# A change to a kernel

A Trainium2 kernel in raw Bass. Each change is traced through the code before it is run; then its result is given, and at the end why.

## The inputs

From the reference program:

~~~python
D_MODEL = 2048
BATCH = 1
SEQ = 128
DEPTH = 2
DEC_BATCH = 1
DEC_SEQ = 128
PAST_LEN = 128
GRID_W = 64
D_MIX = D_MODEL
HEAD_DIM = 128
N_HEADS = (D_MIX // 2) // HEAD_DIM
N_KV_HEADS = 2
GROUP = N_HEADS // N_KV_HEADS
D_ATTN = N_HEADS * HEAD_DIM
D_KV = N_KV_HEADS * HEAD_DIM
ROPE_THETA = 10000.0
Q_BLOCK = 128
D_CONV = D_MIX // 4
CONV_WIDTH = 3
D_RWKV = D_MIX // 4
RWKV_HEAD = 64
RWKV_HEADS = D_RWKV // RWKV_HEAD
DECAY_RANK = 32
A_RANK = 32
GATE_RANK = 96
D_RWKV_IN = 3 * D_RWKV + DECAY_RANK + A_RANK + GATE_RANK
D_IN = D_ATTN + 2 * D_KV + 3 * D_CONV + D_RWKV_IN
SPLIT_IN = [D_ATTN, D_ATTN + D_KV, D_ATTN + 2 * D_KV, D_ATTN + 2 * D_KV + D_CONV,
            D_ATTN + 2 * D_KV + 2 * D_CONV, D_ATTN + 2 * D_KV + 3 * D_CONV]
SPLIT_RWKV = [D_RWKV, 2 * D_RWKV, 3 * D_RWKV, 3 * D_RWKV + DECAY_RANK,
              3 * D_RWKV + DECAY_RANK + A_RANK]
D_FF = -(-(8 * D_MODEL) // (3 * 256)) * 256
N_MOD = 6
EPS = 1e-6
GN_EPS = 64e-5
def setup_inputs(seed: int = 0) -> dict:
    key = jax.random.key(seed)
    ks = jax.random.split(key, 32)
    def nrm(i, shape, scale):
        return jax.random.normal(ks[i], shape, jnp.float32) * scale
    L, D = DEPTH, D_MODEL
    return {
        'x_prompt': nrm(0, (BATCH, SEQ, D), 1.0),
        'x_sample': nrm(1, (DEC_BATCH, DEC_SEQ, D), 1.0),
        'cache_k': nrm(2, (DEC_BATCH, L, PAST_LEN, N_KV_HEADS, HEAD_DIM), 1.0),
        'cache_v': nrm(3, (DEC_BATCH, L, PAST_LEN, N_KV_HEADS, HEAD_DIM), 1.0),
        'state_rwkv': nrm(4, (DEC_BATCH, L, 2, RWKV_HEADS, RWKV_HEAD, RWKV_HEAD), 0.1),
        'c': nrm(5, (DEC_BATCH, D), 1.0),
        'c_ctx': nrm(6, (D,), 1.0),
        'w_ada': nrm(7, (L, D, N_MOD * D), D ** -0.5),
        'b_ada': nrm(8, (L, N_MOD * D), 0.01),
        'norm_g': 1.0 + nrm(9, (L, 4, D), 0.05),
        'w_in': nrm(10, (L, D, D_IN), D ** -0.5),
        'q_norm': 1.0 + nrm(11, (L, HEAD_DIM), 0.05),
        'k_norm': 1.0 + nrm(12, (L, HEAD_DIM), 0.05),
        'conv_w': nrm(13, (L, CONV_WIDTH, D_CONV), CONV_WIDTH ** -0.5),
        'rwkv_mu': 0.5 + nrm(14, (L, D_RWKV_IN), 0.1),
        'rwkv_w0': nrm(15, (L, 2, D_RWKV), 1.0),
        'rwkv_w_up': nrm(16, (L, 2, DECAY_RANK, D_RWKV), 0.1),
        'rwkv_a0': nrm(17, (L, 2, D_RWKV), 0.1),
        'rwkv_a_up': nrm(18, (L, 2, A_RANK, D_RWKV), 0.1),
        'rwkv_g_up': nrm(19, (L, GATE_RANK, D_RWKV), GATE_RANK ** -0.5),
        'rwkv_k_k': 0.85 + nrm(20, (L, D_RWKV), 0.02),
        'rwkv_k_a': 1.0 + nrm(21, (L, D_RWKV), 0.02),
        'rwkv_r_k': nrm(22, (L, RWKV_HEADS, RWKV_HEAD), 0.1),
        'rwkv_ln_g': 1.0 + nrm(23, (L, D_RWKV), 0.05),
        'rwkv_ln_b': nrm(24, (L, D_RWKV), 0.01),
        'w_out': nrm(25, (L, D_MIX, D), D_MIX ** -0.5),
        'w_gate': nrm(26, (L, D, D_FF), D ** -0.5),
        'w_up': nrm(27, (L, D, D_FF), D ** -0.5),
        'w_down': nrm(28, (L, D_FF, D), D_FF ** -0.5),
    }
def setup_inputs(seed=0):
    import zlib
    import numpy as np
    out = dict(_drawn_inputs(seed))
    spreads = {}
    factors = {'state_rwkv': 8.0, 'q_norm': 8.0, 'rwkv_ln_g': 6.694, 'rwkv_ln_b': 54.455}
    for name, (base, spread) in spreads.items():
        noise = np.random.default_rng([zlib.crc32(name.encode()), seed]).standard_normal(out[name].shape)
        drawn = base * np.exp(spread * noise) if base else spread * noise
        out[name] = __import__('jax').numpy.asarray(drawn.astype(out[name].dtype))
    for name, factor in factors.items():
        out[name] = (out[name] * factor).astype(out[name].dtype)
    return out
~~~

## The kernel

This version passes the check below. Parts that the changes do not touch are left out, as marked.

~~~python
from contextlib import ExitStack
import numpy as np
import concourse.bass as bass
from concourse import mybir
F32 = mybir.dt.float32
F32R = mybir.dt.float32r
U32 = mybir.dt.uint32
ALU = mybir.AluOpType
ACT = mybir.ActivationFunctionType
AX = mybir.AxisListType.X
P = 128
LAYERS = 2
D = 2048
KT = D // P
NW = 512
# ... lines 16 to 20 left out
D_RW = 512
RW_HEADS, RH = 8, 64
FT = D_RW // P
OFF_CONV = D_ATT
OFF_RW = OFF_CONV + 3 * D_CONV
RANK, GATE_RANK = 32, 96
D_RWIN = 3 * D_RW + 2 * RANK + GATE_RANK
# ... lines 28 to 33 left out
LEVELS = 6
CPT = KT // 2
LEAD = 4
SLOTS = 2 * LEAD
WIN_TILES = -(-D_IN // NW)
WIN_LAST = D_IN - (WIN_TILES - 1) * NW
OUT_TILES = D // NW
FF_TILES = D_FF // NW
# ... lines 42 to 44 left out
Q_WOUT = Q_ADA2 + 16 * 2
Q_FFN = Q_WOUT + OUT_TILES * 2
Q_LAYER = Q_FFN + FF_TILES * 6
ADA_EARLY = 8
FFN_CHUNKS = 3 * CPT
C_ID, C_BO, C_BM, C_LV = 0, 128, 256, 384
C_I2 = C_LV + LEVELS * HALF
# ... lines 52 to 58 left out
COL_MU, COL_W0, COL_A0, COL_KK, COL_KA, COL_RK, COL_LG, COL_LB, COL_CV = 0, 14, 22, 30, 34, 38, 42, 46, 50
ROWS_P = 62
COL_NG = ROWS_P
# ... lines 62 to 68 stand in the diff
def constants():
    c = np.zeros((P, C_ALL), np.float32)
    i = np.arange(P)
# ... lines 72 to 75 left out
    for n in range(LEVELS):
# ... lines 77 to 97 left out
def hybrid_trunk(nc, A, O):
    ctx = ExitStack()
    with ctx:
        def sb(name, shape, dt=F32, at=ctx):
            return at.enter_context(nc.sbuf_tensor(name, shape, dt))
        def sem(name):
            return ctx.enter_context(nc.semaphore(name))
# ... lines 105 to 117 left out
        wg = sb("wg", [GATE_RANK, D_RW])
# ... lines 119 to 121 left out
        s0all = sb("s0all", [P, 2, FT, RH])
# ... lines 123 to 128 left out
        bank = [ctx.enter_context(nc.psum_tensor(f"bank{i}", [P, NW], F32)) for i in range(8)]
# ... lines 130 to 147 left out
        with ExitStack() as ph:
            uT = sb("uT", [P, 14, 2, 130], F32, ph)
            with ExitStack() as ph2:
# ... lines 151 to 156 left out
                xg = sb("xg", [GATE_RANK, 2, P], F32, ph2)
                wS = sb("wS", [64, 2, P], F32, ph2)
                gS = sb("gS", [GATE_RANK, P], F32, ph2)
# ... lines 160 to 177 left out
        with ExitStack() as ph:
            o = sb("o", [P, 2, D], F32, ph)
            with ExitStack() as ph2:
                xs = sb("xs", [P, 2, D], F32, ph2)
                tf = sb("tf", [P, 2, NW], F32, ph2)
# ... lines 183 to 201 left out
        passed = sem("passed")
        con_in, c_in, x_in = sem("con_in"), sem("c_in"), sem("x_in")
        cs_done = sem("cs_done")
        raw_full = [sem(f"raw_full{n}") for n in range(SLOTS)]
        hi_ready, lo_ready = sem("hi_ready"), sem("lo_ready")
        chunk_used = sem("chunk_used")
        rows_out, ada_post = sem("rows_out"), sem("ada_post")
        evac_v, evac_s = sem("evac_v"), sem("evac_s")
        par_rows, par_tabs = sem("par_rows"), sem("par_tabs")
        prm_zero, cols_T = sem("prm_zero"), sem("cols_T")
        end_pe, end_act, end_dve, end_pool = sem("end_pe"), sem("end_act"), sem("end_dve"), sem("end_pool")
        vsteps, fsteps = sem("vsteps"), sem("fsteps")
        sq_in, ms_in, rs_in, xs_in = sem("sq_in"), sem("ms_in"), sem("rs_in"), sem("xs_in")
        nt_T, nt_f, nt_hi, nt_lo = sem("nt_T"), sem("nt_f"), sem("nt_hi"), sem("nt_lo")
        nt_m, nt_fa = sem("nt_m"), sem("nt_fa")
        rg_m, rg_T = sem("rg_m"), sem("rg_T")
        rr_v, rp_T = sem("rr_v"), sem("rp_T")
        ac_v, rw_S1, rw_S1s, rw_W2, rw_R2 = (sem(n) for n in ("ac_v", "rw_S1", "rw_S1s", "rw_W2", "rw_R2"))
        cv_T, cv_ch, cv_z, cv_m, cv_out = sem("cv_T"), sem("cv_ch"), sem("cv_z"), sem("cv_m"), sem("cv_out")
        at_ms, at_rs, at_qk, at_T = sem("at_ms"), sem("at_rs"), sem("at_qk"), sem("at_T")
# ... lines 222 to 227 stand in the diff
        rw_stage, rw_lr, rw_sig, rw_aa = sem("rw_stage"), sem("rw_lr"), sem("rw_sig"), sem("rw_aa")
        rw_s0, rw_VS, rw_Vt, rw_c, rw_E = sem("rw_s0"), sem("rw_VS"), sem("rw_Vt"), sem("rw_c"), sem("rw_E")
        rw_kr, rw_A, rw_m, rw_S0s = sem("rw_kr"), sem("rw_A"), sem("rw_m"), sem("rw_S0s")
        rw_bo, rw_bon, rw_bg, rw_bgT, rw_bgs = sem("rw_bo"), sem("rw_bon"), sem("rw_bg"), sem("rw_bgT"), sem("rw_bgs")
        rw_mA = sem("rw_mA")
        rw_bv, rw_lo = sem("rw_bv"), sem("rw_lo")
        rw_R, rw_Rs, rw_SA, rw_SAs = sem("rw_R"), sem("rw_Rs"), sem("rw_SA"), sem("rw_SAs")
        lv_X0, lv_C, lv_U, lv_Us, lv_XM, lv_X = (sem(n) for n in ("lv_X0", "lv_C", "lv_U", "lv_Us", "lv_XM", "lv_X"))
        rw_Y, rw_ST, rw_y, rw_mean, rw_yc, rw_y2 = (sem(n) for n in ("rw_Y", "rw_ST", "rw_y", "rw_mean", "rw_yc", "rw_y2"))
        rw_var, rw_vs, rw_vr, rw_o, rw_hi = (sem(n) for n in ("rw_var", "rw_vs", "rw_vr", "rw_o", "rw_hi"))
        ST_v, st_out, y_out = sem("ST_v"), sem("st_out"), sem("y_out")
        ff_s, ff_g, ff_u, ff_T, ff_hi, ff_lo, dn_out = (sem(n) for n in (
# ... lines 240 to 243 left out
        def ffn_base(l, j):
            return l * Q_LAYER + Q_FFN - 2 + 6 * j + (2 * min(j - 1, ADA_EARLY) if l + 1 < LAYERS else 0)
# ... lines 246 to 251 left out
        def settle(eng):
            eng.sem_inc(passed, 1)
        def phase_end(eng, who, l, k):
            settle(eng)
            eng.drain().then_inc(ENDS[who], 1)
            for name, s in ENDS.items():
                if name != who:
                    eng.wait_ge(s, l * BARS + k + 1)
            settle(eng)
# ... lines 261 to 283 left out
        def _(sp):
# ... lines 285 to 289 left out
            def load(q, c, src, width=NW):
                sp.wait_ge(chunk_used, q * 4 + (c + 1))
                sp.dma_start(rawW[:, c % SLOTS, :, 0:width], src).then_inc(raw_full[c % SLOTS], 16)
            def load_tile(q, w, n0, width=NW):
                for c in range(CPT):
                    load(q, c, w[:, 2 * c:2 * c + 2, bass.ds(n0, width)], width)
# ... lines 296 to 299 left out
            for l in range(LAYERS):
                wada, win, wout, wgate, wup, wdown = (A[n][l].rearrange("(k p) n -> p k n", p=P) for n in (
                    "w_ada", "w_in", "w_out", "w_gate", "w_up", "w_down"))
                ql = l * Q_LAYER
# ... lines 304 to 336 left out
        def _(act):
            def hi(q, c0, c1, width=NW):
                for c in range(c0, c1):
                    act.wait_ge(raw_full[c % SLOTS], q * 8 + 16 * (c // SLOTS + 1))
                    act.wait_ge(chunk_used, q * 4 + (c + 1 + SLOTS - LEAD))
                    act.activation(hiW[:, c % LEAD, :, 0:width], rawW[:, c % SLOTS, :, 0:width],
                                   ACT.Copy).then_inc(hi_ready, 1)
            def tile_done(q):
                act.wait_ge(chunk_used, q * 4 + (CPT + SLOTS))
            def evac(q, out, b, width=NW):
                tile_done(q)
                act.activation(out, bank[b][:, 0:width], ACT.Copy).then_inc(evac_s, 1)
            def squares(xs, src):
                for g in range(2):
                    act.activation(xs[:, g], src[:, g], ACT.Square, accum_out=ss[:, g:g + 1]).then_inc(sq_in, 1)
            def norm(it, tf, sh):
                act.wait_ge(nt_m, it + 1)
                for b in range(8):
                    g, kq = b % 2, b // 2
                    if g == 0:
                        act.wait_ge(nt_T, it * 8 + (b + 2))
                        if kq:
                            act.wait_ge(nt_lo, it * 8 + b)
                        for j in range(4):
                            k = 4 * kq + j
                            e = act.activation(tf[:, 1, j * P:(j + 1) * P], bank[5 + b % 4][:, j * P:(j + 1) * P], ACT.Identity,
                                               bias=modT[:, sh, k, 1:2], scale=modT[:, sh + 1, k, 1:2])
                        e.then_inc(nt_fa, 1)
                        act.wait_ge(nt_f, it * 4 + (kq + 1))
                    else:
                        act.wait_ge(nt_fa, it * 4 + (kq + 1))
                    act.activation(actH[:, 4 * kq:4 * kq + 4, g * P:(g + 1) * P],
                                   tf[:, b % 2].rearrange("p (k t) -> p k t", k=4), ACT.Copy).then_inc(nt_hi, 1)
# ... lines 370 to 400 left out
            def win(l, i0, i1):
                qw, sw = l * Q_LAYER + Q_WIN, l * (WIN_TILES + OUT_TILES)
                for i in range(i0, i1):
                    t = i // CPT
                    width = WIN_LAST if t == WIN_TILES - 1 else NW
                    act.wait_ge(raw_full[i % SLOTS], qw * 8 + 16 * (t + 1))
                    act.wait_ge(chunk_used, qw * 4 + (i + 1 + SLOTS - LEAD))
                    act.activation(hiW[:, i % LEAD, :, 0:width], rawW[:, i % SLOTS, :, 0:width],
                                   ACT.Copy).then_inc(hi_ready, 1)
                    if i >= CPT + LEAD - 1 and i % CPT == LEAD - 1:
                        win_out(l, t - 1)
            def win_out(l, t):
                n0, width = t * NW, WIN_LAST if t == WIN_TILES - 1 else NW
                act.wait_ge(chunk_used, (l * Q_LAYER + Q_WIN) * 4 + (t * CPT + CPT + SLOTS))
                act.activation(proj[:, 1, n0:n0 + width], bank[(1, 3)[t % 2]][:, 0:width], ACT.Copy).then_inc(evac_s, 1)
            def heads_in(l, g):
# ... lines 417 to 424 left out
                act.activation(qT[:, 0:4], bank[4][:].rearrange("p (h t) -> p h t", h=4), ACT.Copy).then_inc(at_ca, 1)
                act.wait_ge(at_T, it * 3 + 3)
                act.activation(kT[:, :, 0:nk].rearrange("p v (s t) -> p s v t", t=P),
                               bank[6][:, 0:2 * nk].rearrange("p (s v t) -> p s v t", v=2, t=P), ACT.Copy).then_inc(at_ca, 1)
# ... lines 429 to 437 left out
            def probs(l, g):
                it = l * 2 + g
                act.wait_ge(at_PT, it * 2 + 1)
                for k in range(g + 1):
                    e = act.activation(pT[:, k, 0:4], bank[4 + 2 * k][:].rearrange("p (h t) -> p h t", h=4), ACT.Copy)
                e.then_inc(at_pa, 1)
            def heads_out(l, g):
                act.wait_ge(at_O, (l * 2 + g) * 2 + 1)
                act.activation(mixF[:, 0:4, g * P:(g + 1) * P], bank[6][:].rearrange("p (h t) -> p h t", h=4),
                               ACT.Copy).then_inc(at_oa, 1)
            def conv(l):
                for g in range(2):
                    act.wait_ge(cv_T, l * 6 + (g + 1))
                    act.activation(chT[:, g], bank[4 + g][:].rearrange("p (f t) -> p f t", f=4), ACT.Copy).then_inc(cv_ch, 1)
            def turn_u(l, b):
                act.wait_ge(u_T, l * 7 + (2 * b + 1))
                act.activation(uT[:, 4 * b:4 * b + 4, 0, 1:129], bank[(6, 4)[b % 2]][:].rearrange("p (f t) -> p f t", f=4),
                               ACT.Copy).then_inc(u_a, 1)
            def turn_low(l):
# ... lines 457 to 468 stand in the diff
                    act.activation(gS[:], wg[:, bass.ds(f * P, P)], ACT.Copy).then_inc(rw_stage, 1)
                    act.wait_ge(rw_lo, it + 1)
# ... lines 471 to 482 left out
                    act.activation(Vt[:], bank[3][:, 0:256].rearrange("p (g c) -> p g c", g=2), ACT.Copy).then_inc(rw_Vt, 1)
# ... lines 484 to 491 left out
                    act.activation(actH[:, part], mixF[:, part], ACT.Copy).then_inc(mix_hi, 1)
                    act.wait_ge(rw_R, it + 1)
                    act.activation(Rs, bank[6][:].rearrange("p (n i) -> p n i", n=4), ACT.Copy).then_inc(rw_Rs, 1)
                    def levels(n, q, first=False):
                        for w in range(2):
                            for d in range(2):
                                if w or not first:
                                    act.wait_ge(lv_U, n + (2 * w + d + 3))
                                    act.activation(U[:, d], bank[d][:, 0:4 * HALF].rearrange("p (s t) -> p s t", s=4),
                                                   ACT.Copy).then_inc(lv_Us, 1)
                            if w == 0 and first:
                                act.wait_ge(rw_bgT, it + 1)
# ... lines 504 to 510 stand in the diff
                        for d in range(2):
                            hs = halves[d][half]
                            e = act.activation(SA[hs, 2 * d:2 * d + 2], bank[7][hs, 2 * d * P:(2 * d + 2) * P].rearrange(
                                "p (n i) -> p n i", n=2), ACT.Copy, scale=-1.0)
                        e.then_inc(said, 1)
                    act.wait_ge(rw_ST, it + 1)
                    act.activation(STs[:], bank[1][:, 0:2 * RH].rearrange("p (d j) -> p d j", d=2), ACT.Copy).then_inc(ST_v, 1)
                    act.wait_ge(ST_v, it + 1)
# ... lines 519 to 524 stand in the diff
                    act.activation(yy[3], yy[2], ACT.Sqrt).then_inc(rw_vr, 1)
                    act.wait_ge(rw_o, it + 1)
                    act.activation(actH[:, bass.ds(f + 12, 1), :], yy[0].unsqueeze(1), ACT.Copy).then_inc(rw_hi, 1)
                    act.wait_ge(st_out, it * 32 + 32)
                    settle(act)
            def ffn(l):
                ql = l * Q_LAYER
                def gate(q, j):
                    tile_done(q)
                    for g in range(2):
                        act.activation(sg[:, g], bank[g][:], ACT.Sigmoid).then_inc(ff_s, 1)
                def turned(j):
                    for g in range(2):
                        act.wait_ge(ff_T, l * (2 * FF_TILES) + j * 2 + (g + 1))
                        act.activation(ffH[:, :, g * P:(g + 1) * P],
                                       bank[4 + g][:].rearrange("p (k t) -> p k t", k=4), ACT.Copy).then_inc(ff_hi, 1)
                def high(j, i0, i1):
                    for i in range(i0, i1):
                        at = place(l, j, i)
                        before = place(l, j, i - LEAD) if i >= LEAD else place(l, j - 1, i + FFN_CHUNKS - LEAD) if j > 1 else at - LEAD
                        act.wait_ge(raw_full[at % SLOTS], 16 * (at // SLOTS + 1))
                        act.wait_ge(chunk_used, before + 1 + SLOTS)
                        act.activation(hiW[:, i % LEAD], rawW[:, at % SLOTS], ACT.Copy).then_inc(hi_ready, 1)
                hi(ql + Q_FFN, 4, 12)
                gate(ql + Q_FFN, 0)
                hi(ql + Q_FFN + 2, 4, 12 if not ada_in(l, 1) else 8)
                if l + 1 < LAYERS:
                    high(1, 0, 4)
                    for j in range(1, FF_TILES):
                        high(j, 4, 12)
                        act.wait_ge(ff_u, l * FF_TILES + j)
                        act.wait_ge(chunk_used, place(l, j, CPT - 1) + 1 + SLOTS)
                        for g in range(2):
                            act.activation(sg[:, g], bank[g][:], ACT.Sigmoid).then_inc(ff_s, 1)
                        turned(j - 1)
                        high(j, 12, 16)
                        if 2 <= j < 7:
                            parameters(l + 1, j - 2)
                        high(j, 16, 28)
                else:
                    with act.Fori(1, FF_TILES) as j:
                        qb = act.snap(ql + (Q_FFN - 2) + j * 6)
                        hi(qb, 4, 12)
                        act.wait_ge(ff_u, l * FF_TILES + j)
                        gate(qb, j)
                        turned(j - 1)
                        hi(qb + 2, 4, 12)
                        hi(qb + 4, 4, 12)
                turned(FF_TILES - 1)
                hi(ffn_base(l, FF_TILES - 1) + 6, 4, 8)
# ... lines 575 to 578 left out
            act.activation(csv, bank[0][:, 0:2 * KT].rearrange("p (g k) -> p g k", g=2), ACT.Copy).then_inc(cs_done, 1)
            act.wait_ge(x_in, 32)
            for l in range(LAYERS):
                ql = kept(act, l * Q_LAYER)
                squares(xs, x)
# ... lines 584 to 586 left out
                phase_end(act, "act", l, 0)
                win(l, 0, 4)
                norm(l * 2, tf, 0)
# ... lines 590 to 612 left out
                turn_u(l, 1)
                win(l, 68, 76)
                turn_u(l, 2)
# ... lines 616 to 640 stand in the diff
        @block.gpsimd
        def _(pool):
            def power(out, in_):
                n = in_.shape[1]
                return pool.tensor_tensor(out, in_, mhalf.to_broadcast([P, n]), ALU.pow)
            def stats(n, l):
                pool.wait_ge(ms_in, l * 4 + (n + 1))
                power(rstd, ms).then_inc(rs_in, 1)
            pool.wait_ge(con_in, 16)
            pool.memset(s0bd[:], 0.0).then_inc(rw_s0, 1)
            for l in range(LAYERS):
                pool.wait_ge(sq_in, l * 8 + 2)
                settle(pool)
                pool.tensor_scalar(ms, ss, 1.0 / D, EPS, ALU.mult, ALU.add).then_inc(ms_in, 1)
                stats(0, l)
                pool.wait_ge(rs_in, l * 4 + 1)
                settle(pool)
                for g in range(2):
                    pool.tensor_scalar(xs[:, g], x[:, g], rstd[:, g:g + 1], None, ALU.mult).then_inc(xs_in, 1)
                phase_end(pool, "pool", l, 0)
                pool.wait_ge(at_ms, l + 1)
                power(qst[:, 104:124], qst[:, 84:104]).then_inc(at_rs, 1)
                pool.wait_ge(at_PT, l * 4 + 4)
                settle(pool)
                pool.memset(mT[:], 0.0).then_inc(cv_z, 1)
                pool.wait_ge(at_O, l * 4 + 4)
# ... lines 667 to 678 stand in the diff
                        e = pool.tensor_copy(s0bd[hs, :, hs], s0all[hs, :, bass.ds(f, 1), :].rearrange("p d f j -> p (d f) j"))
                    e.then_inc(rw_s0, 1)
                    pool.wait_ge(rw_s0, it + 2)
                    unit = con[:, C_I2:C_I2 + HALF].unsqueeze(1).broadcast_to([P, 4, HALF])
                    pool.wait_ge(rw_v, it + 1)
                    settle(pool)
                    for d in range(2):
                        pool.tensor_copy(X[:, d, :, 0:HALF], unit)
                    for d in range(2):
                        pool.wait_ge(rw_mA, it * 2 + (d + 1))
                        for k, hs in enumerate(halves[0]):
                            settle(pool)
                            pool.tensor_copy(AC[hs, d], AE[hs, d, :, hs]).then_inc(ac_v, 1)
                            pool.wait_ge(ac_v, it * 4 + (2 * d + k + 1))
                    settle(pool)
# ... lines 694 to 697 left out
                    pool.wait_ge(lv_C, it * (2 * LEVELS) + 2)
                    settle(pool)
                    for d in range(2):
                        e = pool.tensor_tensor(X[:, d, :, HALF:P], CT[:, d], unit, ALU.add)
# ... lines 702 to 708 stand in the diff
                            settle(pool)
                            pool.tensor_tensor(CT[:, d], AC[:, d],
                                               con[:, bass.ds(v * HALF + C_LV, HALF)].unsqueeze(1).broadcast_to([P, 4, HALF]),
# ... lines 712 to 732 stand in the diff
                    for n in range(2):
                        k = 2 * c + n
                        for g in range(2):
                            out = bank[banks[g]][:, 0:width]
                            Hk, Lk = actH[:, k, g * P:(g + 1) * P], actL[:, k, g * P:(g + 1) * P]
                            mm(out, Hk, hiW[:, c % LEAD, n, 0:width], k == 0, False)
                            mm(out, Hk, loW[:, c % SLOTS, n, 0:width], False, False)
                            e = mm(out, Lk, hiW[:, c % LEAD, n, 0:width], False, k == KT - 1)
                    e.then_inc(chunk_used, 1)
# ... lines 742 to 744 left out
            def ada_chunks(q, c0, c1, b, k0=None):
                for c in range(c0, c1):
                    pe.wait_ge(raw_full[c % SLOTS], q * 8 + 16 * (c // SLOTS + 1))
                    for n in range(2):
                        k = 2 * c + n if k0 is None else k0 + 2 * (c - c0) + n
# ... lines 750 to 756 left out
            def ada(q, a):
                for t in range(2):
                    pe.wait_ge(rows_out, a + (t + 1))
                    ada_chunks(q + 2 * t, 0, CPT, 2 * t)
# ... lines 761 to 771 left out
            def norm(it, xs):
                for b in range(8):
                    g, kq = b % 2, b // 2
                    if b < 2:
                        pe.wait_ge(xs_in, it * 2 + (g + 1))
                    if b >= 4:
                        pe.wait_ge((nt_f, nt_fa)[g], it * 4 + (kq - 1))
                    for j in range(4):
                        e = pe.transpose(bank[4 + b % 4][:, j * P:(j + 1) * P], xs[:, g, (4 * kq + j) * P:(4 * kq + j + 1) * P], ident)
                    e.then_inc(nt_T, 1)
            def win(l, i0, i1):
                sl = l * S_LAYER
                for i in range(i0, i1):
                    t, c = i // CPT, i % CPT
                    width = WIN_LAST if t == WIN_TILES - 1 else NW
# ... lines 787 to 790 left out
                    pe.wait_ge(lo_ready, sl * 4 + (i + 1))
                    for n in range(2):
                        k = 2 * c + n
                        for g in range(2):
                            out = bank[2 * (t % 2) + g][:, 0:width]
                            Hk, Lk = actH[:, k, g * P:(g + 1) * P], actL[:, k, g * P:(g + 1) * P]
                            mm(out, Hk, hiW[:, i % LEAD, n, 0:width], k == 0, False)
                            mm(out, Hk, loW[:, i % SLOTS, n, 0:width], False, False)
                            e = mm(out, Lk, hiW[:, i % LEAD, n, 0:width], False, k == KT - 1)
# ... lines 800 to 864 left out
            def turn_u(l, b):
                evacuated(l, 6 + b)
                for g in range(2):
# ... lines 868 to 871 left out
                    else:
                        pe.wait_ge((u_a, u_v)[g], l * 3 + 1)
# ... lines 874 to 876 left out
                    e.then_inc(u_T, 1)
            def turn_low(l):
                evacuated(l, 9)
                pe.wait_ge(u_a, l * 3 + 2)
                settle(pe)
                for g in range(2):
                    c = OFF_RW + 12 * P
                    pe.transpose(bank[4][0:64, g * P:(g + 1) * P], proj[:, g, c:c + 64], ident)
# ... lines 885 to 898 stand in the diff
                    mm(bank[6][:, 0:256], gS[:], flat(xg[:])).then_inc(rw_lr, 1)
                    pe.wait_ge(rw_sq, it + 1)
# ... lines 901 to 911 left out
                    for d in range(2):
# ... lines 913 to 916 left out
                        for m, left in enumerate((be, ga)):
                            if d == 1 and m == 1:
                                pe.wait_ge(rw_mA, it * 2 + 1)
                                settle(pe)
# ... lines 921 to 940 left out
                    settle(pe)
                    def levels(n, m, v, first=False):
                        for w in range(2):
                            for d in range(2):
                                pe.wait_ge(lv_C, n + (2 * w + d + 1))
                                pe.wait_ge(lv_X, n + (2 * w + d + 1))
                                settle(pe)
# ... lines 948 to 953 left out
                            for d in range(2):
# ... lines 955 to 957 left out
                                settle(pe)
# ... lines 959 to 979 left out
                    pe.wait_ge(lv_X, it * (2 * LEVELS) + (2 * LEVELS + 2))
# ... lines 981 to 1029 left out
            def ffn(l):
                sl = l * S_LAYER
# ... lines 1032 to 1057 left out
                def block_with_ada(j):
                    for i in range(FFN_CHUNKS):
# ... lines 1060 to 1074 left out
                        pe.wait_ge(lo_ready, (sl + S_FFN - 2 + 6 * j) * 4 + (i + 1))
                        for m in range(2):
                            for g in range(2):
                                if i < 2 * CPT:
                                    k, H, L, b, last = 2 * (i % CPT) + m, actH, actL, 2 * (i // CPT), KT - 1
                                else:
                                    k, H, L, b, last = 2 * (i % 2) + m, ffH, ffL, (0, 4)[((i - 2 * CPT) // 2) % 2], 3
# ... lines 1082 to 1088 left out
                        if i == 2 * CPT - 1 and ada_in(l, j - 1):
                            turn_rows(rows1[:, 0], 7).then_inc(ada_post, 1)
                gemm(sl + S_FFN, (0, 1), normed=l * 16 + 8)
                gemm(sl + (S_FFN + 2), (2, 3))
# ... lines 1093 to 1095 left out
                else:
                    with pe.Fori(1, FF_TILES) as j:
                        sb_ = pe.snap(sl + (S_FFN - 2) + j * 6)
                        pe.wait_ge(ff_g, l * FF_TILES + j)
                        pe.wait_ge(dn_out, l * (4 * FF_TILES) + j * 4 - 1)
                        gemm(sb_, (0, 1))
                        pe.wait_ge(dn_out, l * (4 * FF_TILES) + j * 4)
                        turn(j - 1)
                        gemm(sb_ + 2, (2, 3))
# ... lines 1105 to 1107 left out
                down(sl + (S_FFN + 4 + 6 * (FF_TILES - 1)), FF_TILES - 1)
# ... lines 1109 to 1114 left out
            for l in range(LAYERS):
                ql = kept(pe, l * Q_LAYER)
                if l == 0:
                    with pe.Fori(0, 4) as i:
                        ada(kept(pe, ql + Q_ADA01 + i * 4), kept(pe, l * 8 + i * 2))
                pe.wait_ge(par_rows, l * (13 * 16) + 13 * 16)
                settle(pe)
# ... lines 1122 to 1124 left out
                phase_end(pe, "pe", l, 0)
                norm(l * 2, xs)
                sl = kept(pe, l * S_LAYER)
# ... lines 1128 to 1149 left out
                win(l, 58, 66)
                turn_u(l, 1)
                win(l, 66, 74)
# ... lines 1153 to 1172 stand in the diff
            R = Steps(dve, fsteps, FSTEPS)
            TT, TS, STT = dve.tensor_tensor, dve.tensor_scalar, dve.scalar_tensor_tensor
            def lo(s, c0, c1, width=NW):
                for c in range(c0, c1):
                    dve.wait_ge(hi_ready, s * 4 + (c + 1))
                    slot = c % SLOTS
                    TT(loW[:, slot, :, 0:width], rawW[:, slot, :, 0:width], hiW[:, c % LEAD, :, 0:width].bitcast(F32),
                       ALU.subtract).then_inc(lo_ready, 1)
            def tile_done(q):
                dve.wait_ge(chunk_used, q * 4 + (CPT + SLOTS))
            def evac(q, out, b, width=NW):
                tile_done(q)
                dve.tensor_copy(out, bank[b][:, 0:width]).then_inc(evac_v, 1)
# ... lines 1186 to 1194 left out
            def scaled(it, xs):
# ... lines 1196 to 1198 left out
                for g in range(2):
                    TS(xs[:, g], x[:, g], rstd[:, g:g + 1], None, ALU.mult).then_inc(xs_in, 1)
            def norm(it, tf, sh, ng):
                bias = lambda p: col[:, COL_B + p * KT:COL_B + (p + 1) * KT].unsqueeze(2).broadcast_to([P, KT, 2])
                S.step(TT(modT[:, sh], modT[:, sh], bias(sh), ALU.add))
                S.step(TT(modT[:, sh + 1], modT[:, sh + 1], bias(sh + 1), ALU.add))
                S.step(TS(modT[:, sh + 1], modT[:, sh + 1], 1.0, None, ALU.add))
                TT(modT[:, sh + 1], modT[:, sh + 1],
                   col[:, COL_NG + ng * KT:COL_NG + (ng + 1) * KT].unsqueeze(2).broadcast_to([P, KT, 2]), ALU.mult).then_inc(nt_m, 1)
                dve.wait_ge(nt_m, it + 1)
                def low(b):
                    g, kq = b % 2, b // 2
                    dve.wait_ge(nt_hi, it * 8 + (b + 1))
                    a = slice(4 * kq, 4 * kq + 4), slice(g * P, (g + 1) * P)
                    TT(actL[:, a[0], a[1]], tf[:, b % 2].rearrange("p (k t) -> p k t", k=4),
                       actH[:, a[0], a[1]].bitcast(F32), ALU.subtract).then_inc(nt_lo, 1)
                for b in range(0, 8, 2):
                    kq = b // 2
                    dve.wait_ge(nt_T, it * 8 + (b + 1))
                    if b >= 2:
                        dve.wait_ge(nt_lo, it * 8 + (b - 1))
                    for j in range(4):
                        k = 4 * kq + j
                        e = TS(tf[:, 0, j * P:(j + 1) * P], bank[4 + b % 4][:, j * P:(j + 1) * P],
                               modT[:, sh + 1, k, 0:1], modT[:, sh, k, 0:1], ALU.mult, ALU.add)
                    e.then_inc(nt_f, 1)
                    low(b)
                    low(b + 1)
            def residual(it, part, ng):
# ... lines 1228 to 1233 left out
                for g in range(2):
                    for n in range(4):
                        c = slice(n * NW, (n + 1) * NW)
                        dve.wait_ge(rg_T, it * 8 + (4 * g + n + 1))
                        S.mark(STT(xs[:, g, c], o[:, g, c], rstd[:, g:g + 1], bank[4 * g + n][:], ALU.mult, ALU.mult))
                    S.sync()
                    S.mark(TT(x[:, g], x[:, g], xs[:, g], ALU.add))
            def win(l, i0, i1):
                sl = l * S_LAYER
                for i in range(i0, i1):
                    t, slot = i // CPT, i % SLOTS
                    width = WIN_LAST if t == WIN_TILES - 1 else NW
                    dve.wait_ge(hi_ready, sl * 4 + (i + 1))
# ... lines 1247 to 1250 left out
            def win_out(l, t):
                n0, width = t * NW, WIN_LAST if t == WIN_TILES - 1 else NW
                dve.wait_ge(chunk_used, (l * Q_LAYER + Q_WIN) * 4 + (t * CPT + CPT + SLOTS))
                dve.tensor_copy(proj[:, 0, n0:n0 + width], bank[(0, 2)[t % 2]][:, 0:width]).then_inc(evac_v, 1)
# ... lines 1255 to 1335 left out
            def turn_u(l, b):
                dve.wait_ge(u_T, l * 7 + (2 * b + 2))
# ... lines 1338 to 1343 stand in the diff
                S.sync()
                for n, (k, w, out) in enumerate(lr):
                    S.mark(TS(tmp3[0:w, n], tmp3[0:w, n], muh[0:w, k:k + 1], None, ALU.mult))
                S.sync()
                for n, (k, w, out) in enumerate(lr):
                    e = STT(out[:], uT[0:w, k, :, 1:129], omu[0:w, k:k + 1], tmp3[0:w, n], ALU.mult, ALU.add)
                e.then_inc(lr_mix, 1)
# ... lines 1351 to 1357 stand in the diff
                    for n in range(3):
                        a = uT[:, bass.ds(f + 4 * n, 1)]
# ... lines 1360 to 1364 left out
                    for n in range(3):
                        a = uT[:, bass.ds(f + 4 * n, 1), :, 1:129].rearrange("p f g t -> p (f g) t")
# ... lines 1367 to 1411 left out
                    for d in range(2):
# ... lines 1413 to 1416 left out
                        settle(dve)
# ... lines 1418 to 1450 left out
                    for v in range(LEVELS // 2):
                        levels(it * (2 * LEVELS) + v * 4, it * (2 * LEVELS - 2) + v * 4, v, first=v == 0)
# ... lines 1453 to 1465 left out
                    dve.wait_ge(rw_y, it + 1)
                    dve.wait_ge(rw_mean, it + 1)
# ... lines 1468 to 1473 stand in the diff
                    dve.wait_ge(rw_vr, it + 1)
                    R.step(dve.reciprocal(y3, y3))
# ... lines 1476 to 1480 left out
                    TT(actL[:, bass.ds(f + 12, 1)], y0.unsqueeze(1), actH[:, bass.ds(f + 12, 1)].bitcast(F32),
                       ALU.subtract).then_inc(rw_lo, 1)
# ... lines 1483 to 1485 left out
            def ffn(l):
                ql = l * Q_LAYER
                sl = l * S_LAYER
# ... lines 1489 to 1513 left out
                def down_all(q, s, last=False):
                    for n in range(4):
                        if n < 2 or not last:
                            lo(s, 4 + 2 * n, 6 + 2 * n)
                        down(q, n)
                def low(j, i0, i1):
                    for i in range(i0, i1):
                        slot = place(l, j, i) % SLOTS
                        dve.wait_ge(hi_ready, (sl + S_FFN - 2 + 6 * j) * 4 + (i + 1))
                        TT(loW[:, slot], rawW[:, slot], hiW[:, i % LEAD].bitcast(F32), ALU.subtract).then_inc(lo_ready, 1)
                def block_with_ada(j):
                    low(j, 4, 12)
                    dve.wait_ge(chunk_used, place(l, j, CPT - 1) + 1 + SLOTS)
# ... lines 1527 to 1532 left out
                    dve.wait_ge(chunk_used, place(l, j, 2 * CPT - 1) + 1 + SLOTS)
# ... lines 1534 to 1538 left out
                    for n in range(4):
# ... lines 1540 to 1543 left out
                        dve.wait_ge(chunk_used, place(l, j, 2 * CPT + 2 * n + 1) + 1 + SLOTS)
# ... lines 1545 to 1560 left out
                else:
                    with dve.Fori(1, FF_TILES) as j:
# ... lines 1563 to 1568 left out
                        lo(sb_ + 2, 4, 12)
# ... lines 1570 to 1574 left out
                down_all(ffn_base(l, FF_TILES - 1) + 6, sl + (S_FFN + 4 + 6 * (FF_TILES - 1)), last=True)
# ... lines 1576 to 1579 left out
            dve.sem_inc(rw_lo, 1)
# ... lines 1581 to 1584 left out
            for l in range(LAYERS):
                ql = kept(dve, l * Q_LAYER)
                S.start(l)
                if l == 0:
                    dve.memset(prm[:, 0], 0.0).then_inc(prm_zero, 1)
                    with dve.Fori(0, 4) as i:
                        ada(kept(dve, ql + Q_ADA01 + i * 4), i, kept(dve, l * 8 + i * 2))
# ... lines 1592 to 1596 left out
                phase_end(dve, "dve", l, 0)
                sl = kept(dve, l * S_LAYER)
                win(l, 0, 4)
                norm(l * 2, tf, 0, 0)
# ... lines 1601 to 1636 left out
                win(l, 60, 68)
                turn_u(l, 1)
                win(l, 68, 76)
# ... lines 1640 to 1667 stand in the diff
OUTS = {"y_prompt": (1, P, D), "y_sample": (1, P, D), "new_k": (1, LAYERS, P, NKV, HD), "new_v": (1, LAYERS, P, NKV, HD),
        "new_rwkv": (1, LAYERS, 2, RW_HEADS, RH, RH)}
def build(nc, shapes):
# ... lines 1671 to 1682 left out
~~~

## The check

Each version is built for the chip and then run in the instruction-level simulator with its race detector on. The run must end, and the outputs must be finite and agree with the reference within bounds. A version can fail by a data race, a semaphore race, a deadlock, NaN or inf, wrong values, a read of memory that it has not written, or a refusal by the build. The simulator fills memory that was never written with NaN and refuses most reads of bytes that still belong to an earlier tile.

## Change 1, to the kernel above

~~~diff
--- before.py
+++ after.py
@@ -62,7 +62,7 @@
 COL_B = COL_NG + 4 * KT
 COLS = COL_B + 6 * KT
 VSTEPS, FSTEPS = 68, 27
-BARS = 7
+BARS = 5
 S_WOUT = WIN_TILES * 2
 S_FFN = S_WOUT + OUT_TILES * 2
 S_LAYER = S_FFN + FF_TILES * 6
@@ -222,6 +222,7 @@
         at_ca, at_cv, at_S, at_mx = sem("at_ca"), sem("at_cv"), sem("at_S"), sem("at_mx")
         at_P, at_Pn, at_PT, at_pa, at_pv = sem("at_P"), sem("at_Pn"), sem("at_PT"), sem("at_pa"), sem("at_pv")
         at_O, at_oa, at_ov, kv_out = sem("at_O"), sem("at_oa"), sem("at_ov"), sem("kv_out")
+        u_l = sem("u_l")
         u_T, u_a, u_v, mix_hi = sem("u_T"), sem("u_a"), sem("u_v"), sem("mix_hi")
         lr_mix, lr_act, ab_z = sem("lr_mix"), sem("lr_act"), sem("ab_z")
         rw_v, rw_sq, rw_nrm, rw_ns, rw_rs = sem("rw_v"), sem("rw_sq"), sem("rw_nrm"), sem("rw_ns"), sem("rw_rs")
@@ -457,12 +458,12 @@
                 act.wait_ge(u_T, l * 7 + 7)
                 act.activation(uT[0:64, 12, :, 1:129], bank[4][0:64, 0:256].rearrange("p (g t) -> p g t", g=2), ACT.Copy)
                 act.activation(uT[0:GATE_RANK, 13, :, 1:129],
-                               bank[4][0:GATE_RANK, 256:512].rearrange("p (g t) -> p g t", g=2), ACT.Copy)
+                               bank[4][0:GATE_RANK, 256:512].rearrange("p (g t) -> p g t", g=2), ACT.Copy).then_inc(u_l, 1)
             def rwkv(l):
                 act.wait_ge(lr_mix, l + 1)
                 act.activation(xwa[0:32], xwa[0:32], ACT.Tanh)
                 act.activation(xg[:], xg[:], ACT.Sigmoid).then_inc(lr_act, 1)
-                with act.Fori(0, FT) as f:
+                for f in range(FT):
                     it = kept(act, l * FT + f)
                     qa = kept(act, l * Q_LAYER + Q_ADA2 + f * 8)
                     act.activation(wS[:], wla[:, :, bass.ds(f * P, P)], ACT.Copy)
@@ -504,7 +505,7 @@
                                 act.activation(bgt, bank[7][:].rearrange("p (d n j) -> p d n j", d=2, n=2),
                                                ACT.Copy).then_inc(rw_bgs, 1)
                     levels(it * (2 * LEVELS), qa + 2, first=True)
-                    with act.Fori(1, LEVELS // 2) as v:
+                    for v in range(1, LEVELS // 2):
                         levels(kept(act, it * (2 * LEVELS) + v * 4), kept(act, qa + 2 + v * 2))
                     for half, (done, said) in enumerate(((rw_S1, rw_S1s), (rw_SA, rw_SAs))):
                         act.wait_ge(done, it + 1)
@@ -519,6 +520,8 @@
                     for d in range(2):
                         act.dma_start(O["new_rwkv"][0][l][d].rearrange("(f h) i j -> f (h i) j", h=2)[f],
                                       STs[:, d]).then_inc(st_out, 16)
+                    if f == FT - 1:
+                        hi(l * Q_LAYER + Q_WOUT, 0, 2)
                     act.wait_ge(rw_yc, it + 1)
                     act.activation(yy[1], yy[0], ACT.Square).then_inc(rw_y2, 1)
                     act.wait_ge(rw_vs, it + 1)
@@ -616,25 +619,23 @@
                 win(l, 76, 80)
                 win_out(l, WIN_TILES - 1)
                 turn_low(l)
-                phase_end(act, "act", l, 1)
                 rwkv(l)
-                phase_end(act, "act", l, 2)
-                hi(ql + Q_WOUT, 0, 4)
+                hi(ql + Q_WOUT, 2, 4)
                 for i in range(2):
                     q = ql + Q_WOUT + i * 4
                     hi(q, 4, 12)
                     evac(q, o[:, 1, 2 * i * NW:(2 * i + 1) * NW], 1)
                     hi(q + 2, 4, 12)
                     evac(q + 2, o[:, 1, (2 * i + 1) * NW:(2 * i + 2) * NW], 3)
+                phase_end(act, "act", l, 1)
+                squares(xs, o)
+                phase_end(act, "act", l, 2)
+                squares(xs, x)
+                norm(l * 2 + 1, tf, 3)
+                ffn(l)
                 phase_end(act, "act", l, 3)
                 squares(xs, o)
                 phase_end(act, "act", l, 4)
-                squares(xs, x)
-                norm(l * 2 + 1, tf, 3)
-                ffn(l)
-                phase_end(act, "act", l, 5)
-                squares(xs, o)
-                phase_end(act, "act", l, 6)
             act.dma_start(O["y_prompt"][0], x[:, 0, :]).then_inc(y_out, 16)
             act.dma_start(O["y_sample"][0], x[:, 1, :]).then_inc(y_out, 16)
             act.wait_ge(y_out, 32)
@@ -667,12 +668,13 @@
                 settle(pool)
                 pool.memset(uT[:, :, :, 0:1], 0.0)
                 pool.memset(uT[:, :, :, 129:130], 0.0)
-                phase_end(pool, "pool", l, 1)
+                pool.wait_ge(u_T, l * 7 + 7)
+                settle(pool)
                 pool.memset(AE[:], 0.0)
                 pool.memset(BF[:], 0.0).then_inc(ab_z, 1)
                 pool.wait_ge(ab_z, l + 1)
                 settle(pool)
-                with pool.Fori(0, FT) as f:
+                for f in range(FT):
                     it = kept(pool, l * FT + f)
                     for h in range(2):
                         hs = slice(RH * h, RH * h + RH)
@@ -702,7 +704,7 @@
                     e.then_inc(lv_X0, 1)
                     pool.wait_ge(lv_X0, it + 1)
                     settle(pool)
-                    with pool.Fori(1, LEVELS) as v:
+                    for v in range(1, LEVELS):
                         n = kept(pool, it * (2 * LEVELS) + v * 2)
                         for d in range(2):
                             pool.wait_ge(lv_U, n + (d + 1))
@@ -712,21 +714,22 @@
                                                ALU.mult).then_inc(lv_C, 1)
                     pool.wait_ge(lv_C, it * (2 * LEVELS) + 2 * LEVELS)
                     settle(pool)
+                phase_end(pool, "pool", l, 1)
+                stats(1, l)
                 phase_end(pool, "pool", l, 2)
-                phase_end(pool, "pool", l, 3)
-                stats(1, l)
-                phase_end(pool, "pool", l, 4)
                 pool.memset(o[:], 0.0)
                 stats(2, l)
-                phase_end(pool, "pool", l, 5)
+                phase_end(pool, "pool", l, 3)
                 stats(3, l)
-                phase_end(pool, "pool", l, 6)
+                phase_end(pool, "pool", l, 4)
         @block.tensor
         def _(pe):
             def mm(out, a, b, start=True, stop=True):
                 return pe.matmul(out, a, b, start=start, stop=stop, skip_group_check=True)
-            def gemm(s, banks, width=NW, normed=None):
+            def gemm(s, banks, width=NW, normed=None, mixed=None):
                 for c in range(CPT):
+                    if mixed is not None and c == CPT - 1:
+                        pe.wait_ge(rw_lo, mixed)
                     if normed is not None:
                         pe.wait_ge(nt_lo, normed + 2 * (c // 2) + 2)
                     pe.wait_ge(lo_ready, s * 4 + (c + 1))
@@ -885,14 +888,16 @@
                     e = pe.transpose(bank[4][0:GATE_RANK, 256 + g * P:256 + (g + 1) * P], proj[:, g, c + 64:c + 160], ident)
                 e.then_inc(u_T, 1)
             def rwkv(l):
-                pe.wait_ge(lr_act, l + 1)
+                pe.wait_ge(u_v, l * 3 + 3)
                 settle(pe)
-                with pe.Fori(0, FT) as f:
+                for f in range(FT):
                     it = kept(pe, l * FT + f)
                     qa = kept(pe, l * Q_LAYER + Q_ADA2 + f * 8)
                     flat = lambda t: t.rearrange("p g t -> p (g t)")
                     ada_chunks(qa, 0, 8, 7)
+                    pe.wait_ge(lr_act, l + 1)
                     pe.wait_ge(rw_stage, it + 1)
+                    settle(pe)
                     for d in range(2):
                         mm(bank[1][:, d * 256:(d + 1) * 256], wS[0:32, d], flat(xwa[0:32]))
                         mm(bank[2][:, d * 256:(d + 1) * 256], wS[32:64, d], flat(xwa[32:64]))
@@ -1153,20 +1158,21 @@
                 turn_u(l, 2)
                 win(l, 74, 80)
                 turn_low(l)
-                phase_end(pe, "pe", l, 1)
                 rwkv(l)
-                phase_end(pe, "pe", l, 2)
+                pe.wait_ge(ST_v, (l + 1) * FT)
                 for i in range(4):
                     free(l, WIN_TILES + i)
-                    gemm(sl + (S_WOUT + i * 2), (0, 1) if i % 2 == 0 else (2, 3))
-                phase_end(pe, "pe", l, 3)
+                    if i == 1:
+                        pe.wait_ge(rw_vs, (l + 1) * FT)
+                    gemm(sl + (S_WOUT + i * 2), (0, 1) if i % 2 == 0 else (2, 3), mixed=(l + 1) * FT + 1)
+                phase_end(pe, "pe", l, 1)
                 residual(l * 2, 2)
-                phase_end(pe, "pe", l, 4)
+                phase_end(pe, "pe", l, 2)
                 norm(l * 2 + 1, xs)
                 ffn(l)
-                phase_end(pe, "pe", l, 5)
+                phase_end(pe, "pe", l, 3)
                 residual(l * 2 + 1, 5)
-                phase_end(pe, "pe", l, 6)
+                phase_end(pe, "pe", l, 4)
         @block.vector
         def _(dve):
             S = Steps(dve, vsteps, VSTEPS)
@@ -1338,6 +1344,8 @@
                 dve.tensor_copy(uT[:, 4 * b:4 * b + 4, 1, 1:129],
                                 bank[(6, 4)[b % 2] + 1][:].rearrange("p (f t) -> p f t", f=4)).then_inc(u_v, 1)
             def rwkv(l):
+                dve.wait_ge(u_l, l + 1)
+                dve.wait_ge(u_a, l * 3 + 3)
                 lr = ((12, 64, xwa), (13, GATE_RANK, xg))
                 for n, (k, w, out) in enumerate(lr):
                     S.mark(TT(tmp3[0:w, n], uT[0:w, k, :, 0:128], uT[0:w, k, :, 2:130], ALU.add))
@@ -1351,7 +1359,7 @@
                 dve.wait_ge(lr_mix, l + 1)
                 settle(dve)
                 flat = lambda t: t.rearrange("p g t -> p (g t)")
-                with dve.Fori(0, FT) as f:
+                for f in range(FT):
                     it = kept(dve, l * FT + f)
                     qa = kept(dve, l * Q_LAYER + Q_ADA2 + f * 8)
                     R.start(it)
@@ -1468,6 +1476,8 @@
                     TT(y0, y0, bank[2][:, 0:256], ALU.subtract).then_inc(rw_yc, 1)
                     tile_done(qa + 6)
                     dve.tensor_copy(rows3[:, 1], bank[3][:]).then_inc(rr_v, 1)
+                    if f == FT - 1:
+                        lo(l * S_LAYER + S_WOUT, 0, 2)
                     dve.wait_ge(rw_yc, it + 1)
                     dve.wait_ge(rw_var, it + 1)
                     TS(y2, bank[2][:, 256:512], GN_EPS, None, ALU.add).then_inc(rw_vs, 1)
@@ -1640,28 +1650,26 @@
                 turn_u(l, 2)
                 win(l, 76, 80)
                 win_out(l, WIN_TILES - 1)
-                phase_end(dve, "dve", l, 1)
                 rwkv(l)
-                phase_end(dve, "dve", l, 2)
-                lo(sl + S_WOUT, 0, 4)
+                lo(sl + S_WOUT, 2, 4)
                 for i in range(2):
                     q, s = ql + Q_WOUT + i * 4, sl + (S_WOUT + i * 4)
                     lo(s, 4, 12)
                     evac(q, o[:, 0, 2 * i * NW:(2 * i + 1) * NW], 0)
                     lo(s + 2, 4, 12)
                     evac(q + 2, o[:, 0, (2 * i + 1) * NW:(2 * i + 2) * NW], 2)
-                phase_end(dve, "dve", l, 3)
+                phase_end(dve, "dve", l, 1)
                 residual(l * 2, 2, 1)
-                phase_end(dve, "dve", l, 4)
+                phase_end(dve, "dve", l, 2)
                 scaled(l * 2 + 1, xs)
                 norm(l * 2 + 1, tf, 3, 2)
                 if l + 1 < LAYERS:
                     dve.memset(prm[:, 0], 0.0).then_inc(prm_zero, 1)
                 ffn(l)
-                phase_end(dve, "dve", l, 5)
+                phase_end(dve, "dve", l, 3)
                 residual(l * 2 + 1, 5, 3)
                 S.end()
-                phase_end(dve, "dve", l, 6)
+                phase_end(dve, "dve", l, 4)
 INS = ["x_prompt", "x_sample", "cache_k", "cache_v", "state_rwkv", "c", "c_ctx", "w_ada", "b_ada", "norm_g", "w_in",
        "q_norm", "k_norm", "conv_w", "rwkv_mu", "rwkv_w0", "rwkv_w_up", "rwkv_a0", "rwkv_a_up", "rwkv_g_up",
        "rwkv_k_k", "rwkv_k_a", "rwkv_r_k", "rwkv_ln_g", "rwkv_ln_b", "w_out", "w_gate", "w_up", "w_down"]
~~~

### Trace

1. Hunks in order.
 - `BARS` goes from 7 to 5, which changes the thresholds on the `end_*` semaphores.
 - New semaphore `u_l`.
 - ACT `turn_low` increments `u_l` on its second copy (`uT` plane 13).
 - ACT, Pool, PE and DVE loops over `f`, ACT levels and Pool levels: `Fori` becomes `range`.
 - ACT at f=3 adds `hi(Q_WOUT, 0, 2)`: `hiW` slots 0-1, `rawW` slots 0-1.
 - ACT, Pool, PE and DVE lose two barriers, before and after `rwkv`. The rest are renumbered 1..4.
 - Pool waits `u_T >= 7l+7` before the `AE`/`BF` memsets.
 - PE `gemm` gains `mixed`, a wait on `rw_lo` at c=7.
 - PE `rwkv` starts on `u_v`, and the `lr_act` wait moves after `ada_chunks`.
 - PE adds waits on `ST_v` and `rw_vs` before the output GEMMs.
 - DVE `rwkv` starts on `u_l` and `u_a`, and does `lo(S_WOUT, 0, 2)` at f=3.

2. Barrier numbering. `eng.wait_ge(s, l * BARS + k + 1)` has k=0..4 on each engine. Layer 0 gives 1..5 and layer 1 gives 6..10. All four engines call k=0,1,2,3,4 once per layer, so each `end_*` semaphore reaches 5 and then 10. The old 3,4,5,6 map to 1,2,3,4 on every engine, and Pool's `stats(1)`, the memset of `o`, `stats(2)` and `stats(3)` keep their places relative to them. No mismatch there.

3. Unrolled loops. For l=0, `it` is 0,1,2,3; for l=1 it is 4..7. ACT levels run v=1,2 with `qa + 2 + v*2` = qa+4, qa+6. Pool levels run v=1..5 with n = 12it+2..12it+10. These are the values the dynamic loops gave. `bass.ds(f, 1)` receives a Python integer, and the shapes stay equal.

4. The output GEMM's operands. c=7 reads k=14 and 15, which f=2 and f=3 write. `dve.sem_inc(rw_lo, 1)` gives 1 at the start, and each f adds 1, so l=0 ends at 5 = `(l+1)*FT+1`, and l=1 at 9. c=6 reads k=12 and 13 (f=0,1). ACT passes `act.wait_ge(rw_lo, it + 1)` at f=2 and f=3 (3 and 4 for l=0) before later work that PE consumes, so those are covered through PE's own waits in f=3. DVE's first two `lo_ready` increments for WOUT come late in f=3, as do ACT's first two `hi_ready` ones.

5. Banks for the output GEMM. i=0 uses banks 0 and 1. Bank 1's state columns are read by ACT's `STs` copy, and `pe.wait_ge(ST_v, (l+1)*FT)` covers that. i=1 uses banks 2 and 3: `rw_vs` sits on the DVE read of `bank[2][:, 256:512]`, after the bank 3 copy to `rows3`. The remaining PE tail (981-1029) and the body of `free` are left out, so bank 0's last reader cannot be checked line by line.

6. Can ACT's early `hi` hang? c=0 and c=1 wait `chunk_used >= q*4+5` and `q*4+6`. The load rule, c+1 with eight slots, implies an initial 8, so c=1 needs the sixth chunk of the last adaptive tile used. ACT has not yet produced `rw_y2`. If PE issues that sixth chunk after the variance product there is a cycle. Those PE lines are left out. The choice of two chunks instead of four fits a placement with the sixth chunk earlier. No deadlock can be shown.

7. `o` over `uT`. The two stacks reuse addresses: `uT` is 14*2*130*4 = 14560 bytes per partition, `o` is 16384. The first writes to `o` follow `tile_done(q)`, hence c=7, hence the final `rw_lo`, which follows the DVE reads of `uT`. The old post-`rwkv` barrier is replaced here.

8. Now the barrier before `rwkv`. What did it order? One item is ACT's `uT` planes 12 and 13 to DVE. DVE now has `dve.wait_ge(u_l, l + 1)`, the increment is on the second copy, and ACT's queue is strict FIFO. A second item is ACT's `turn_u` planes, closed by `dve.wait_ge(u_a, l * 3 + 3)`. A third is PE's reads of `proj` before Pool's clears, closed by `u_T >= 7l+7`.

9. A fourth item is Pool's zeros at the edges of `uT`:
 `pool.memset(uT[:, :, :, 0:1], 0.0)` and `pool.memset(uT[:, :, :, 129:130], 0.0)`. Neither has a `then_inc`. Their completion used to be published by Pool's `phase_end` 1, which drains and increments `end_pool`. That call is gone. The first increment Pool makes afterwards is `ab_z`, on the `BF` memset.

10. Who reads those columns first? DVE `rwkv`, n=0: `TT(tmp3[0:w, n], uT[0:w, k, :, 0:128], uT[0:w, k, :, 2:130], ALU.add)` with k=12, w=64. The first operand includes column 0, the second column 129. Both are Pool's bytes. ACT's copies fill only 1:129.

11. Is the pair ordered another way? DVE's waits before this instruction are `u_l` (ACT) and `u_a` (ACT). ACT's `turn_low` waits `u_T` (PE). PE's `turn_low` waits `evacuated` and `u_a`. Could the chain lead back to Pool after the edge memsets? Pool's last earlier increment is `cv_z`, on the `mT` memset, issued before `pool.wait_ge(at_O, l * 4 + 4)` and so before the edges. A chain through `cv_z` ends too early. `settle` only increments `passed` and orders nobody else. Any later DVE wait on `ab_z` comes after `lr_mix` is produced, too late for this read.

12. Reverse direction: Pool's new `u_T` wait places `AE` after PE's reads, but does not tell DVE anything. So the write of columns 0 and 129 and the DVE read have no path between them, on layer 0 already. In time Pool likely finishes these memsets long before DVE gets there, so the values would probably be right; the ordering is still missing.

13. PE's start: `u_v >= 3l+3` comes from DVE's third `turn_u`. `ada_chunks(qa, 0, 8, 7)` writes bank 7, and then `lr_act` and `rw_stage` guard banks 1 and 2. The win outputs of those banks precede `rwkv` on both readers. ACT's `rw_stage` comes after `win_out` on ACT, and `lr_act` follows DVE's `lr_mix`, which follows DVE's `win_out`.

14. Weighing. The missing edge in steps 9-12 holds on every schedule and is met in layer 0 at the first `rwkv` instruction of DVE. The hang of step 6 rests on unseen lines and would be later. The forecast is a report by the race detector on `uT` between Pool's edge memset and DVE's `tensor_tensor`.

Verdict before the run: it fails with a data race (chance of passing: 7 in 100).

### Result

The version failed with a data race.

~~~text
RaceCondition: Single-core race (core 0)
READ(uT) without proper synchronization with prior op WRITE(uT) which is Pool instruction #13, but this READ is only synchronized with Pool instructions through #12.
Prior Instruction I-4346 :  PL Memset out=[dt.float32@uT_set:[[3640, 128], [130, 28]]] mode=Const constant=0 
Current Instruction I-18145 : DVE TensorTensor wait:S[u_a]>=3 out=[dt.float32@tmp3_set:[[768, 64], [1, 256]]] in=[dt.float32@uT_set+3120:[[3640, 64], [130, 2], [1, 128]], dt.float32@uT_set+3122:[[3640, 64], [130, 2], [1, 128]]] op=AluOpType.add  update:S[vsteps]++1
~~~

## Trying a fix

Steps 9 to 11 already found this fault. `WRITE(uT)`, Pool instruction #13, is the memset with offset 0 and step 130: column 0. The DVE add reads from +3120 and +3122, plane 12, waits `u_a` at 3, and is ordered only after Pool #12. A Pool increment behind both edge memsets must reach DVE.

~~~diff
--- before.py
+++ after.py
@@ -223,5 +223,5 @@
         at_P, at_Pn, at_PT, at_pa, at_pv = sem("at_P"), sem("at_Pn"), sem("at_PT"), sem("at_pa"), sem("at_pv")
         at_O, at_oa, at_ov, kv_out = sem("at_O"), sem("at_oa"), sem("at_ov"), sem("kv_out")
-        u_l = sem("u_l")
+        u_l, u_z = sem("u_l"), sem("u_z")
         u_T, u_a, u_v, mix_hi = sem("u_T"), sem("u_a"), sem("u_v"), sem("mix_hi")
         lr_mix, lr_act, ab_z = sem("lr_mix"), sem("lr_act"), sem("ab_z")
@@ -668,5 +668,5 @@
                 settle(pool)
                 pool.memset(uT[:, :, :, 0:1], 0.0)
-                pool.memset(uT[:, :, :, 129:130], 0.0)
+                pool.memset(uT[:, :, :, 129:130], 0.0).then_inc(u_z, 1)
                 pool.wait_ge(u_T, l * 7 + 7)
                 settle(pool)
@@ -1345,4 +1345,5 @@
                                 bank[(6, 4)[b % 2] + 1][:].rearrange("p (f t) -> p f t", f=4)).then_inc(u_v, 1)
             def rwkv(l):
+                dve.wait_ge(u_z, l + 1)
                 dve.wait_ge(u_l, l + 1)
                 dve.wait_ge(u_a, l * 3 + 3)
~~~

The increment follows both edge memsets in Pool's queue, and DVE waits for 1 and then 2, one increment per layer, before any read of the edge columns. Pool reaches it without needing DVE's `rwkv`, so it adds no cycle. One more semaphore should fit. The larger risk is a second fault hidden so far: the early `hi` may wait for a chunk that PE issues only after `rw_y2`, or another removed barrier edge may be missing. Chance of passing: 64 in 100.

The patched version passed the check.

The run confirms that the edge on `u_z` closes the reported race and that the build takes the extra semaphore. It also rules out the two further risks named in the forecast for the simulated run; the patched version was not run on a chip. The patch cures the fault and keeps every part of the change. DVE waits for the two edge memsets, not for Pool's later `AE` and `BF` memsets, so that overlap stays allowed.

## Why change 1 failed

Program order on Pool tells DVE nothing: a write is ordered before another engine's read only through a semaphore. Before the change, Pool's `phase_end(pool, "pool", l, 1)` drained the engine and DVE's own `phase_end` waited for it ahead of `rwkv(l)`.

The Trainium skill's overview states that engines run in parallel and order only through semaphores, so a chip has the hazard too. How often a chip would read stale edges was not measured.

The trace in hindsight. The forecast was right. Steps 9 to 11 decided it.

Step 9 is false in "The first increment Pool makes afterwards is `ab_z`": `settle(pool)` increments `passed` first. Step 11's "Pool's last earlier increment is `cv_z`" errs likewise, since a `settle(pool)` stands between the `at_O` wait and the memsets. Nothing printed waits on `passed`, so the conclusion stands.

Steps 5, 6, 11 and 13 rested partly on left-out lines, and step 8's third item on allocations not printed; step 12's timing is a guess. The hang asked about in step 6 is settled for the simulator: the patched version keeps that early `hi` and ends.

To carry over. When an all-engine barrier is replaced by point-to-point semaphores, list every read and write that stood before it on each engine, zeroed borders included, and find the increment and the chain of waits, or the drain, that now order it before each conflicting access on another engine, and on the same engine where only the barrier's drain ordered the two.
